# A change to a kernel

A Trainium2 kernel in Tile. Each change is traced through the code before it is run; then its result is given, and at the end why.

## The inputs

From the reference program:

~~~python
D_MODEL = 1024
BATCH = 1
SEQ = 256
DEPTH = 2
F32 = jnp.float32
CTX_LEN = 256
GRID_W = 64
HEAD_DIM = 64
GROUP_WIDTH = D_MODEL // 4
BLOCK = 128
NORM_EPS = 1e-6
ROPE_BASE = 10000.0
SWA_HEADS = GROUP_WIDTH // HEAD_DIM
SWA_KV_HEADS = SWA_HEADS // 2
WINDOW = 128
RET_HEADS = GROUP_WIDTH // HEAD_DIM
RET_CHUNK = 128
DIFF_HEADS = GROUP_WIDTH // HEAD_DIM
DIFF_DIM = HEAD_DIM // 2
LRU_WIDTH = GROUP_WIDTH
LRU_BLOCKS = 4
LRU_BLOCK = LRU_WIDTH // LRU_BLOCKS
CONV_WIDTH = 4
LRU_C = 8.0
D_FF = 2816
N_EXPERTS = 8
TOP_K = 2
D_FF_EXPERT = 3584
PROJ_WIDTHS = (
    SWA_HEADS * HEAD_DIM, SWA_KV_HEADS * HEAD_DIM, SWA_KV_HEADS * HEAD_DIM,
    RET_HEADS * HEAD_DIM, RET_HEADS * HEAD_DIM, RET_HEADS * HEAD_DIM, RET_HEADS * HEAD_DIM,
    DIFF_HEADS * 2 * DIFF_DIM, DIFF_HEADS * 2 * DIFF_DIM, DIFF_HEADS * HEAD_DIM,
    LRU_WIDTH, LRU_WIDTH)
D_IN = sum(PROJ_WIDTHS)
kernel_name = 'hybrid_parallel_heads_dit_block'
~~~

The reference program's inputs, by name, type and shape:

~~~text
x: float32 [1, 256, 1024]
c: float32 [1, 1024]
ctx: float32 [1, 256, 1024]
c_ctx: float32 [1024]
w_ada: float32 [2, 1024, 6144]
b_ada: float32 [2, 6144]
g_norm1: float32 [2, 1024]
g_norm2: float32 [2, 1024]
w_in: float32 [2, 1024, 2816]
w_out: float32 [2, 1024, 1024]
attn_sink: float32 [2, 4]
ret_decay_logit: float32 [2, 2, 4]
ret_gn: float32 [2, 256]
diff_lambda: float32 [2, 4, 32]
diff_gn: float32 [2, 256]
conv_w: float32 [2, 4, 256]
conv_b: float32 [2, 256]
lru_wa: float32 [2, 2, 4, 64, 64]
lru_ba: float32 [2, 2, 256]
lru_wx: float32 [2, 2, 4, 64, 64]
lru_bx: float32 [2, 2, 256]
lru_lambda: float32 [2, 2, 256]
ffn_w1: float32 [1, 1024, 2816]
ffn_w3: float32 [1, 1024, 2816]
ffn_w2: float32 [1, 2816, 1024]
moe_router: float32 [1, 1024, 8]
moe_w1: float32 [1, 8, 1024, 3584]
moe_w3: float32 [1, 8, 1024, 3584]
moe_w2: float32 [1, 8, 3584, 1024]
final_norm: float32 [1024]
~~~

## The kernel

This version passes the check below. Parts that the changes do not touch are left out, as marked.

~~~python
import math
from contextlib import ExitStack, nullcontext
import numpy as np
import concourse.bass as bass
import concourse.tile as tile
from concourse import mybir
F32 = mybir.dt.float32
F32R = mybir.dt.float32r
I32 = mybir.dt.int32
U32 = mybir.dt.uint32
AF = mybir.ActivationFunctionType
ALU = mybir.AluOpType
AX = mybir.AxisListType
PSUM = bass.MemoryType.PSUM
P = 128
D = 1024
KT = D // P
NL = 256
NT = 512
HD = 64
WINDOW = 128
EPS = 1e-6
FF = 2816
NF = FF // P
HF = NF // 2
NE = 8
FE = 3584
NCH = FE // 512
CAPS = ((128,), (128, 64), (128,), (128,), (64,), (64,), (64,), (64,))
SHORT = ((64,), (128, 64), (128,), (64,), (64,), (64,), (64,), (64,))
ORDER = ((0, 7), (4, 3), (1, 1), (4, 4), (1, 1), (5, 4), (1, 1), (5, 3), (2, 7), (6, 1), (1, 1), (6, 4), (1, 1),
         (6, 2), (3, 7), (7, 2), (1, 1), (7, 3), (1, 1), (7, 2))
ORDER_SHORT = ((0, 3), (1, 1), (0, 3), (2, 1), (0, 1), (3, 2), (1, 1), (3, 3), (2, 1), (3, 2), (4, 1), (1, 1), (4, 3),
               (2, 1), (4, 3), (1, 1), (5, 3), (2, 1), (5, 3), (1, 1), (5, 1), (6, 2), (2, 1), (6, 3), (1, 1), (6, 2),
               (7, 1), (2, 1), (7, 3), (1, 1), (7, 1), (2, 1), (7, 2))
OVER = tuple(sum(c) for c in CAPS)
def paired(caps):
    return caps == (64,)
NEG = -1e30
GELU_C = math.sqrt(2.0 / math.pi)
_LC = {}
# ... lines 42 to 50 left out
NCST = _off
_TA = {n: i * P for i, n in enumerate(("ident", "ones", "half", "r64", "r32"))}
NTA = P * len(_TA)
_TR = {n: i * P for i, n in enumerate(("iota", "iota64", "fold"))}
NTR = P * len(_TR)
NTS = P + 32
_TM = {"ma": 0, "mb": P, "cosA": 256, "sinA": 512, "cosR": 768, "sinR": 1024, "cosD": 1280, "sinD": 1536}
NTM = 1792
TICKS = (((0,) * 8, 0, 1, 1), ((0,) * 8, 0, 1, 2))
class Net:
    def __init__(self, ctx, tc, I, out):
# ... lines 62 to 64 left out
        self.const = ctx.enter_context(tc.tile_pool(name="const", bufs=1))
        self.cst = self.const.tile([P, NCST], F32, name="cst")
        self.tab = self.const.tile([P, NTA], F32, name="tab")
        self.X = self.const.tile([P, KT, NT], F32, name="X")
        self.mod = [self.const.tile([P, 48, 2], F32, name=f"mod{l}") for l in range(2)]
        self.amp = [[self.const.tile([P, KT, 2], F32, name=f"amp{l}{i}") for i in range(2)] for l in range(2)]
        self.sc = self.const.tile([P, KT, 32], F32, name="sc")
# ... lines 72 to 82 left out
    def acopy(self, o, i):
        self.nc.scalar.activation(o, i, AF.Copy)
    def nm(self, s):
        self.uid += 1
        return f"{s}_{self.uid}"
    def c(self, name, l=0, i=None, n=1):
        o, w = _LC[l, name]
        return self.cst[:, o:o + w] if i is None else self.cst[:, o + i:o + i + n]
    def t(self, name, n=P):
        if name in _TR:
            return self.tabr[:, _TR[name]:_TR[name] + n]
        return self.tab[:, _TA[name]:_TA[name] + n]
    def stile(self, tag, dt, base, i):
        n = self.nr[i]
        self.nr[i] += 1
        more = self.extra[1 + i] if self.extra else 0
        own = n % (base + more) >= base
        pool, bufs, t = (self.extra[0], more, tag + "x") if own else (self.stream, base, tag)
        return pool, dict(tag=t, bufs=bufs)
    def dq(self):
        self.ndq += 1
        return self.nc.scalar if self.ndq <= 8 and self.ndq % 2 else self.nc.sync
    def raw(self, src, n=2048):
        if self.ring:
            t = self.ring[self.nr[0] % len(self.ring)]
            self.nr[0] += 1
        else:
            pool, kw = self.stile("raw", F32, 3, 0)
            t = pool.tile([P, 2048], F32, name=self.nm("raw"), **kw)
        self.dq().dma_start(t[:, :n], src)
        return t
    def wtile(self, name):
        pool, kw = self.stile("w", F32R, 3, 1)
        return pool.tile([P, 2048], F32R, name=self.nm(name), **kw)
# ... lines 117 to 133 left out
    def weights(self, src, n=2048, step=1024):
        return self.split(self.raw(src, n), n, step)
    def to_parts(self, hi, lo, src):
        self.nc.scalar.activation(hi, src, AF.Copy)
        return self.nc.vector.tensor_sub(lo, src, hi.bitcast(F32))
    def mm3(self, out, lhi, llo, rhi, rlo, first, last):
        mm = self.nc.tensor.matmul
        mm(out, llo, rhi, start=first, stop=False)
        mm(out, lhi, rlo, start=False, stop=False)
        mm(out, lhi, rhi, start=False, stop=last)
    def silu_c(self):
        nc = self.nc
        nc.vector.memset(self.sc, 0.0)
        cc = self.c("c")
        th = self.const.tile([P, 16], F32, name="thc")
        nc.scalar.activation(th, cc, AF.Tanh, scale=0.5)
        nc.vector.scalar_tensor_tensor(th, th, 1.0, cc, ALU.add, ALU.mult)
        nc.vector.tensor_scalar(self.sc[:, :, 0:2], th.rearrange("p (k s) -> p k s", s=2), 0.5, None, ALU.mult)
    def scratch(self, pool, bufs):
        return lambda name: pool.tile([P, 512], F32, tag="t", name=self.nm(name), bufs=bufs)
    def ada(self, l, g, scratch):
        nc = self.nc
        st = {}
        def step(k):
            if k == 0:
                st["ps"] = self.ps.tile([P, 512], F32, tag="ada", name=self.nm("ada"), bufs=1)
            w = self.raw(self.I["ada"][l, g, k])
            for j in range(4):
                nc.tensor.matmul(st["ps"][32 * j:32 * j + 32, :], self.sc[:, k, :], w[:, j * 512:(j + 1) * 512],
                                 start=k == 0, stop=k == KT - 1)
        def last():
            sb = scratch()("adas")
            nc.scalar.activation(sb, st["ps"], AF.Copy)
            pt = self.ps.tile([P, 512], F32, tag="tp", name=self.nm("adat"))
# ... lines 168 to 181 left out
    def ada_first(self, b, scratch):
        nc = self.nc
        ps = self.ps.tile([P, 512], F32, tag="ada", name=self.nm("ada"), bufs=1)
# ... lines 185 to 191 left out
        pt = self.ps.tile([P, 512], F32, tag="tp", name=self.nm("adat"))
        for c in range(4):
            nc.tensor.transpose(pt[:, c * P:(c + 1) * P], sb[:, c * P:(c + 1) * P], self.t("ident"))
        r = self.const.tile([P, 4, 2], F32, tag="rs", name=self.nm("adar"), bufs=2)
# ... lines 196 to 203 left out
    def tick(self, n=1):
        for _ in range(n):
            if self.bg:
                self.bg.pop(0)()
    def mcol(self, l, i, k, s):
        return self.mod[l][:, i * 8 + k, s:s + 1]
    def squares(self, k, n, pool):
        nc = self.nc
        sq = pool("nsq" if k else "nacc")
        nc.scalar.activation(sq[:, :n], self.X[:, k, :n], AF.Square)
        if k:
            nc.vector.tensor_add(self.acc[:, :n], self.acc[:, :n], sq[:, :n])
        else:
            self.acc = sq
    def rstd(self, n, pool):
        return self.inv_rms(self.acc, n, 1.0 / D, 1, pool)
    def inv_rms(self, sq, n, scale, halves, pool):
# ... lines 221 to 224 left out
        pc = self.ps.tile([P, 512], F32, tag="tp", name=self.nm("nms"))
        for t in range(nt):
            nc.tensor.matmul(pc[:, t * halves:(t + 1) * halves], sq[:, t * P:(t + 1) * P], cols, start=True, stop=True)
        r = self.const.tile([P, 8], F32, tag="rs", name=self.nm("rs"), bufs=2)
        nc.scalar.activation(r[:, :nt * halves], pc[:, :nt * halves], AF.Sqrt, bias=self.c("eps"), scale=scale)
        nc.vector.reciprocal(r[:, :nt * halves], r[:, :nt * halves])
        pr = self.ps.tile([P, 512], F32, tag="tp", name=self.nm("nrb"))
# ... lines 232 to 240 left out
        return pr
    def modulate(self, l, i, n, hhi, hlo, r, k, tmp):
        nc = self.nc
        y = tmp()
        for s in range(n // NL):
            c = slice(s * NL, (s + 1) * NL)
            a, b = self.amp[l][i][:, k, s:s + 1], self.mcol(l, 3 * i, k, s)
            nc.vector.scalar_tensor_tensor(y[:, c], self.X[:, k, c], a, r[:, c], ALU.mult, ALU.mult)
            nc.scalar.activation(hhi[:, k, c], y[:, c], AF.Identity, bias=b)
            nc.vector.scalar_tensor_tensor(hlo[:, k, c], y[:, c], b, hhi[:, k, c].bitcast(F32), ALU.add, ALU.subtract)
    def mixers(self, l, r=None):
# ... lines 252 to 254 left out
        with ExitStack() as cx:
            mp = cx.enter_context(tc.tile_pool(name=f"mix{l}", bufs=1))
            hhi = self.hp.tile([P, KT, NT], F32R, tag="hhi", name=f"hhi{l}")
            hlo = self.hp.tile([P, KT, NT], F32R, tag="hlo", name=f"hlo{l}")
            self.tm = mp.tile([P, NTM], F32, name=f"tm{l}")
            bd = mp.tile([P, 8, P], F32, name=f"bd{l}")
            self.mp = mp
            mk = {"o": lambda: mp.tile([P, KT, NT], F32, tag="o", name=self.nm("o")),
                  "V": lambda: mp.tile([P, 4, 640], F32, tag="V", name=self.nm("V"))}
# ... lines 264 to 301 left out
            def proj(w, i, n):
                hi, lo = w[i]
                ps = self.ps.tile([P, 512], F32, tag="mm", name=self.nm("pp"))
                for k in range(KT):
                    s = slice(k * P, (k + 1) * P)
                    self.mm3(ps[:, :n], hi[:, s], lo[:, s], hhi[:, k, :n], hlo[:, k, :n], k == 0, k == KT - 1)
                return ps
            def pair(j, n):
                w = self.weights(I["win"][l, j])
                self.tick(TICKS[l][0][j])
                return [proj(w, i, n) for i in range(2)]
# ... lines 313 to 328 left out
            ohi = self.hp.tile([P, KT, NT], F32R, tag="hhi", name=f"ohi{l}")
            olo = self.hp.tile([P, KT, NT], F32R, tag="hlo", name=f"olo{l}")
            for k in range(KT):
                self.to_parts(ohi[:, k, :nq], olo[:, k, :nq], o[:, k, :nq])
            for j in range(4):
                w = self.weights(I["wout"][l, j])
                for i in range(2):
                    m = 2 * j + i
                    hi, lo = w[i]
                    ps = self.ps.tile([P, 512], F32, tag="mm", name=self.nm("po"))
# ... lines 339 to 347 left out
    def vproj(self, l, ch, hhi, hlo):
        nc = self.nc
        mm = nc.tensor.matmul
        pv = [self.ps.tile([P, 512], F32, tag=t, name=self.nm("pv")) for t in ("mm", "mm", "sc", "sc")]
        for k0 in range(0, KT, 2):
            if k0 % 4 == 0:
                w = self.weights(self.I["winv"][l, ch, k0 // 4], 1280, 640)
            V = yield
# ... lines 356 to 363 left out
        for tt in range(4):
            nc.scalar.activation(V[:, tt, ch * 320:(ch + 1) * 320], pv[tt][:, :320], AF.Copy)
        yield
    def residual(self, l, i, m, ps, n):
        for s in range(n // NL):
            sl = slice(s * NL, (s + 1) * NL)
            self.nc.vector.scalar_tensor_tensor(self.X[:, m, sl], ps[:, sl], self.mcol(l, i, m, s),
                                                self.X[:, m, sl], ALU.mult, ALU.add)
    SLOTS = dict(qk=10, a=8, p=5, pt=3, n=3, hn=2)
    def T(self, name, tag="a"):
        return self.mp.tile([P, 520], F32, tag=tag, name=self.nm(name), bufs=self.SLOTS[tag])[:, :512]
    def S(self, name, n=1, bufs=4):
        return self.mp.tile([P, n], F32, tag=f"s{n}", name=self.nm(name), bufs=bufs)
    def softplus_neg(self, out, z, n):
        nc = self.nc
        w = self.mp.tile([P, 5, n], F32, tag="spn", name=self.nm("spn"), bufs=2)
# ... lines 380 to 394 left out
    def small(self, l):
        nc, mp = self.nc, self.mp
        r = {}
        sp2 = mp.tile([P, 2, 4], F32, name=f"sp2{l}")
# ... lines 399 to 402 left out
        hb = mp.tile([P, 8], F32, name=f"hb{l}")
# ... lines 404 to 406 left out
        lg = mp.tile([P, 4, 8], F32, name=f"lg{l}")
# ... lines 408 to 412 left out
        lam = mp.tile([P, 4], F32, name=f"lam{l}")
        dl2 = mp.tile([P, 2, 32], F32, name=f"dl2{l}")
# ... lines 415 to 422 left out
        gn = mp.tile([P, 4], F32, name=f"gn{l}")
# ... lines 424 to 427 left out
    def decay(self, h, lg, dist):
        nc = self.nc
        dpos, dneg, dl = dist
        W = []
# ... lines 432 to 444 left out
    def tmv(self, name):
        return self.tm[:, _TM[name]:_TM[name] + NL]
    def rope(self, ps, n, scale, kind, rot):
        nc = self.nc
        q = self.T("rp", "qk")
        nc.scalar.activation(q[:, :n], ps[:, :n], AF.Copy, scale=scale)
        pr = self.ps.tile([P, 512], F32, tag="tp", name=self.nm("rot"))
        nc.tensor.matmul(pr[:, :NL], self.t(rot), q[:, :NL], start=True, stop=True)
        m = self.T("rm", "n")
        nc.vector.tensor_mul(m[:, :NL], pr[:, :NL], self.tmv("sin" + kind))
        nc.vector.tensor_mul(q[:, :NL], q[:, :NL], self.tmv("cos" + kind))
        nc.vector.tensor_add(q[:, :NL], q[:, :NL], m[:, :NL])
        return q
    def silu_in(self, ps, n):
        nc = self.nc
        g = self.T("sg", "qk")
        nc.scalar.activation(g[:, :n], ps[:, :n], AF.Tanh, scale=0.5)
        nc.vector.scalar_tensor_tensor(g[:, :n], g[:, :n], 1.0, ps[:, :n], ALU.add, ALU.mult)
        return g
    def gelu_in(self, ps, n):
        nc = self.nc
        y, z = self.T("gy"), self.T("gz", "n")
        nc.scalar.activation(y[:, :n], ps[:, :n], AF.Copy)
        nc.scalar.activation(z[:, :n], ps[:, :n], AF.Square)
        nc.vector.tensor_scalar(z[:, :n], z[:, :n], 0.044715, 1.0, ALU.mult, ALU.add)
        nc.vector.tensor_mul(z[:, :n], z[:, :n], y[:, :n])
        nc.scalar.activation(z[:, :n], z[:, :n], AF.Tanh, scale=GELU_C)
        nc.vector.scalar_tensor_tensor(y[:, :n], z[:, :n], 1.0, y[:, :n], ALU.add, ALU.mult)
        return y
    def lru_in(self, l, j, ps):
        nc = self.nc
        xp = self.mp.tile([P, 520], F32, tag="a", name=self.nm("xp"), bufs=self.SLOTS["a"])
# ... lines 477 to 487 left out
    def lru(self, l, j, u, gl, bd, cols, o, full):
# ... lines 489 to 491 left out
        for d in range(2):
            th = []
            for g in range(2):
                ps = self.ps.tile([P, 512], F32, tag="sc", name=self.nm("gate"))
# ... lines 496 to 523 left out
    def head_rstd(self, y, n):
        nc = self.nc
        sq = self.T("hq", "hn")
        nc.scalar.activation(sq[:, :n], y[:, :n], AF.Square)
        return self.inv_rms(sq, n, 1.0 / HD, 2, lambda name: self.T(name, "n"))
    def transpose_p(self, ps, nk):
        nc = self.nc
        out = []
        for i0 in range(0, nk, 2):
            pt = self.ps.tile([P, 512], F32, tag="tp", name=self.nm("ptp"))
# ... lines 534 to 541 left out
    def blocks(self, full):
        return [(0, 0, 4), (P, 0, 4)] + ([(2 * P, NL, 2), (3 * P, NL, 2)] if full else [])
    def pv(self, po, q0, k0, nk, pts, V, vcols):
        for i in range(nk):
            for hd, vcol in enumerate(vcols):
                c = (2 * (i % 2) + hd) * P
                self.nc.tensor.matmul(po[hd * HD:(hd + 1) * HD, q0:q0 + P], V[:, k0 // P + i, vcol:vcol + HD],
                                      pts[i // 2][:, c:c + P], start=i == 0, stop=i == nk - 1)
    def diff(self, l, q, k, V, cols, o, full):
        nc = self.nc
        n = NT if full else NL
        for j in range(2):
            po = self.ps.tile([P, 512], F32, tag="acc", name=self.nm("do"), bufs=1)
            for q0, k0, nk in self.blocks(full):
                w = nk * P
                pw = []
                for h in (2 * j, 2 * j + 1):
                    pm = []
                    mx = self.S("mx", 8, 6)
                    for m in range(2):
                        r = (h % 2) * HD + 32 * m
                        ps = self.ps.tile([P, 512], F32, tag="sc", name=self.nm("ds"))
# ... lines 564 to 583 left out
    def swa(self, l, q, k, V, cols, o, full):
# ... lines 585 to 587 left out
        for j in range(2):
            po = self.ps.tile([P, 512], F32, tag="acc", name=self.nm("ao"), bufs=1)
            r = j * HD
            for bi, (q0, k0, nk) in enumerate(self.blocks(full)):
                w = nk * P
                pw = []
                for h in (2 * j, 2 * j + 1):
                    ps = self.ps.tile([P, 512], F32, tag="sc", name=self.nm("as"))
# ... lines 596 to 614 left out
    def retention(self, l, q, k, g, V, cols, o, full):
# ... lines 616 to 622 left out
        for j in range(2):
            po = self.ps.tile([P, 512], F32, tag="acc", name=self.nm("ro"), bufs=1)
            for h in (2 * j, 2 * j + 1):
                r = (h % 2) * HD
                W = self.decay(h, cols["lg"], dist)
                self.tick(TICKS[l][2])
                for qs, keys in [(0, ((0, 0), (1, 0), (2, 1), (3, 1)))] + ([(NL, ((2, 0), (3, 0)))] if full else []):
                    for i, (kt, tb) in enumerate(keys):
                        if i % 2 == 0:
                            ps = self.ps.tile([P, 512], F32, tag="sc", name=self.nm("rs"))
# ... lines 633 to 646 left out
    def ffn(self, l):
        nc, I = self.nc, self.I
        with self.tc.tile_pool(name="ffn", bufs=1) as fp:
            hhi = self.hp.tile([P, KT, NT], F32R, tag="hhi", name="fhhi")
            hlo = self.hp.tile([P, KT, NT], F32R, tag="hlo", name="fhlo")
# ... lines 652 to 660 left out
            for hf in range(2):
                uhi = fp.tile([P, HF, NT], F32R, tag="uhi", name=f"uhi{hf}")
                ulo = fp.tile([P, HF, NT], F32R, tag="ulo", name=f"ulo{hf}")
                f = 0
                while f < HF:
                    nf = 2 if f == 0 else 1
                    w = [self.weights(I["ffn13"][hf * HF + f + i]) for i in range(nf)]
                    pss = [[self.ps.tile([P, 512], F32, tag=t, name=self.nm("pf")) for t in ("mm", "sc")] for _ in range(nf)]
# ... lines 669 to 675 left out
                    for i in range(nf):
                        u = fp.tile([P, NT], F32, tag="u", name=self.nm("u"), bufs=2)
# ... lines 678 to 682 left out
                for m in range(KT):
                    w = self.weights(I["ffn2"][hf, m], HF * P)
                    ps = self.ps.tile([P, 512], F32, tag=("mm", "sc")[m % 2], name=self.nm("pf2"))
# ... lines 686 to 694 left out
    def route_start(self, l):
        nc, rp = self.nc, self.rp
        st = self.rt = {}
        mk = st["mk"] = lambda name, shape, dt=F32: rp.tile(shape, dt, name=name)
# ... lines 699 to 703 left out
        def step(half):
# ... lines 705 to 708 left out
            pt = self.ps.tile([P, 512], F32, tag="ada", name=self.nm("sht"), bufs=1)
# ... lines 710 to 714 left out
            pb = self.ps.tile([P, 512], F32, tag="ada", name=self.nm("shr"), bufs=1)
# ... lines 716 to 723 left out
    def route_step(self, l, m):
        nc, st = self.nc, self.rt
        x = self.X[:, m, :NL]
        if m == 0:
            st["lg"] = [self.ps.tile([P, 512], F32, tag="tp", name=self.nm("lgt")) for _ in range(2)]
            st["zt"] = [self.ps.tile([P, 512], F32, tag=t, name=self.nm("zt"), bufs=n)
# ... lines 730 to 739 left out
        for tt in range(2):
# ... lines 741 to 743 left out
    def route(self, l):
        nc, st = self.nc, self.rt
        mk = st["mk"]
        tab = st["tab"]
        upper, io8 = tab[:, :P], tab[:, P:P + 8]
        ps = self.ps.tile([P, 512], F32, tag="mm", name=self.nm("rss"))
        for tt in range(2):
            nc.tensor.matmul(ps[:, tt:tt + 1], st["acc"][:, tt * P:(tt + 1) * P], self.t("ones", 1), start=True, stop=True)
        rs = st["rs"] = mk("rrs", [P, 2])
        nc.scalar.activation(rs, ps[:, :2], AF.Sqrt, bias=self.c("eps"), scale=1.0 / D)
        nc.vector.reciprocal(rs, rs)
        M = mk("M", [P, 2, NE])
        gate = mk("gate", [P, 2, NE])
        T2 = range(2)
        lg, mx, fx, w, oh = ([mk(f"{n}{tt}", sh) for tt in T2] for n, sh in (
            ("lgt", [P, NE]), ("mx", [P, 8]), ("fx", [P, 8]), ("w", [P, 4]), ("oh", [P, 2, NE])))
        ix = [mk(f"ix{tt}", [P, 8], U32) for tt in T2]
        for tt in T2:
            nc.vector.scalar_tensor_tensor(lg[tt], st["lg"][tt][:, :NE], rs[:, tt:tt + 1], st["bias"], ALU.mult, ALU.add)
            nc.vector.max(mx[tt], lg[tt])
            nc.vector.max_index(ix[tt], mx[tt], lg[tt])
            nc.vector.tensor_copy(fx[tt], ix[tt])
            nc.vector.tensor_scalar(oh[tt][:, 1], io8, fx[tt][:, 1:2], None, ALU.is_equal)
            nc.vector.scalar_tensor_tensor(M[:, tt], io8, fx[tt][:, 0:1], oh[tt][:, 1], ALU.is_equal, ALU.add)
        ps = self.ps.tile([P, 512], F32, tag="mm", name="cnt")
        MM = M.rearrange("p t e -> p (t e)")
        nc.tensor.matmul(ps[:, 0:16], upper, MM, start=True, stop=True)
        nc.tensor.matmul(ps[:, 16:32], self.t("ones"), MM, start=True, stop=True)
        pm = mk("pm", [P, 2, NE])
        nc.vector.tensor_scalar(pm, M, -4096.0, 4096.0, ALU.mult, ALU.add)
        self.rows(0, M[:, :, 0])
        nc.vector.tensor_add(pm, pm, ps[:, 0:16].rearrange("p (t e) -> p t e", t=2))
        nc.vector.tensor_add(pm[:, 1], pm[:, 1], ps[:, 16:24])
        tot = mk("tot", [P, 2, NE])
        nc.vector.tensor_copy(tot.rearrange("p t e -> p (t e)"), ps[:, 16:32])
        st["top"], st["fx"] = (mx, oh, w), fx
        st["lists"] = tot, pm, gate
        self.spos, self.sgate = ([[v[:, tt, 0:1]] for tt in T2] for v in (pm, gate))
    def rows(self, half, after):
        nc, st = self.nc, self.rt
        late = st["mk"](f"late{half}", [P, 2])
        nc.vector.scalar_tensor_tensor(late, after, 0.0, st["rs"], ALU.mult, ALU.add)
        for tt in range(2):
            xs = self.X[:, 4 * half:4 * half + 4, NL + tt * P:NL + (tt + 1) * P]
            zt = st["zt"][2 * tt + half].rearrange("p (k c) -> p k c", k=4)
            ins = nc.vector.scalar_tensor_tensor(xs, zt, late[:, tt:tt + 1], xs, ALU.mult, ALU.add)
        return ins
    def gates(self):
        nc, st = self.nc, self.rt
        T2 = range(2)
        mx, oh, w = st["top"]
        gate = st["lists"][2]
        for tt in T2:
            nc.vector.tensor_sub(w[tt][:, 0:1], mx[tt][:, 1:2], mx[tt][:, 0:1])
            nc.scalar.activation(w[tt][:, 1:2], w[tt][:, 0:1], AF.Exp)
            nc.vector.tensor_scalar(w[tt][:, 2:3], w[tt][:, 1:2], 1.0, None, ALU.add)
            nc.vector.reciprocal(w[tt][:, 2:3], w[tt][:, 2:3])
            nc.vector.tensor_mul(w[tt][:, 3:4], w[tt][:, 1:2], w[tt][:, 2:3])
            nc.vector.tensor_scalar(oh[tt][:, 0], st["tab"][:, P:P + 8], st["fx"][tt][:, 0:1], w[tt][:, 2:3],
                                    ALU.is_equal, ALU.mult)
            nc.vector.scalar_tensor_tensor(gate[:, tt], oh[tt][:, 1], w[tt][:, 3:4], oh[tt][:, 0], ALU.mult, ALU.add)
    def rank(self):
        nc, st = self.nc, self.rt
        mk, tab = st["mk"], st["tab"]
        io8, low = tab[:, P:P + 8], tab[:, P + 8:P + 16]
        over, short = tab[:, P + 16:P + 24], tab[:, P + 24:P + 32]
        tot, pm, gate = st["lists"]
        key, cmp, rank = mk("key", [P, NE]), mk("cmp", [P, NE, NE]), mk("rank", [P, NE])
        nc.vector.tensor_scalar(key, low, 1e-3, None, ALU.mult)
        ln = mk("len", [P, NE])
        nc.vector.tensor_add(ln, tot[:, 0], tot[:, 1])
        nc.vector.tensor_add(key, key, ln)
        kf = key.unsqueeze(1).to_broadcast([P, NE, NE])
        ke = key.unsqueeze(2).to_broadcast([P, NE, NE])
        nc.vector.tensor_tensor(cmp, kf, ke, ALU.is_gt)
        nc.vector.reduce_sum(rank, cmp, AX.X)
        perm = mk("perm", [P, NE, NE])
        nc.vector.tensor_tensor(perm, rank.unsqueeze(1).to_broadcast([P, NE, NE]),
                                io8.unsqueeze(2).to_broadcast([P, NE, NE]), ALU.is_equal)
        def by_slot(name, v):
            tmp = mk(name + "_t", [P, NE, NE])
            nc.vector.tensor_mul(tmp, perm, v.unsqueeze(1).to_broadcast([P, NE, NE]))
            r = mk(name, [P, NE])
            nc.vector.reduce_sum(r, tmp, AX.X)
            return r
        order = by_slot("order", io8)
        count = by_slot("count", ln)
        self.oi, self.ci = mk("oi", [P, NE], I32), mk("ci", [P, NE + 2], I32)
        nc.vector.tensor_copy(self.oi, order)
        more = mk("more", [P, NE + 2])
        for c, v in ((NE + 1, short), (NE, over)):
            nc.vector.tensor_sub(more[:, :NE], count, v)
            nc.vector.tensor_scalar(more[:, :NE], more[:, :NE], 0.0, None, ALU.max)
            nc.vector.reduce_sum(more[:, c:c + 1], more[:, :NE], AX.X)
        nc.vector.tensor_copy(self.ci, more)
        self.rows(1, self.rt["lists"][1][:, :, 0])
        self.gates()
        for n, v, at in (("sp", pm, self.spos), ("sg", gate, self.sgate)):
            for tt in range(2):
                r = by_slot(f"{n}{tt}", v[:, tt])
                at[tt] += [r[:, q:q + 1] for q in range(1, NE)]
    def places(self, s, base, width):
        nc, mo = self.nc, self.mo
        G = mo.tile([P, 2, P], F32, tag="G", name=self.nm("G"), bufs=2)
        sp = mo.tile([P, 4], F32, tag="spb" if s == 1 else "sp", name=self.nm("spb"),
                     bufs=2 if s == 1 else 3)
        for tt in range(2):
            at = self.spos[tt][s]
            if base:
                nc.vector.tensor_scalar(sp[:, tt:tt + 1], at, float(-base), None, ALU.add)
                at = sp[:, tt:tt + 1]
            nc.vector.tensor_scalar(G[:, tt], self.t("iota" if width == P else "iota64"), at, None, ALU.is_equal)
        return G, sp
    def gather(self, s, base, width, first=False, whole=False):
        nc, mo, aux = self.nc, self.mo, self.aux
        big = "b" if s == 1 else ""
        G, sp = self.places(s, base, width)
        GT = mo.tile([P, NL], F32R, tag="GT" + big, name=self.nm("GT"), bufs=2 if big else 3)
        if whole:
            xs = [mo.tile([P, KT, 64], F32, tag="xn", name=self.nm("xn"), bufs=2)]
        else:
            xs = [mo.tile([P, KT, P], F32R, tag=f"x{i}{big}{width if big else ''}", name=self.nm("xg"),
                          bufs=1 if big else 2) for i in range(2 if width == P else 1)]
        nk = 512 // width
        for part in range(KT // nk):
            pool, tag = (self.hpp, "h") if part and first else (aux, "x")
            px = pool.tile([P, 512], F32, tag=tag, name=self.nm("px"))
            for k in range(nk):
                kk = part * nk + k
                for tt in range(2):
                    nc.tensor.matmul(px[:, k * width:(k + 1) * width], self.X[:, kk, NL + tt * P:NL + (tt + 1) * P],
                                     G[:, tt, :width], start=tt == 0, stop=tt == 1)
            v = px.rearrange("p (k c) -> p k c", k=nk)
            sl = slice(part * nk, (part + 1) * nk)
            if whole:
                self.acopy(xs[0][:, sl], v)
            elif width == P:
                self.to_parts(xs[0][:, sl], xs[1][:, sl], v)
            else:
                self.to_parts(xs[0][:, sl, :64], xs[0][:, sl, 64:], v)
        pt = aux.tile([P, 512], F32, tag="x", name=self.nm("gt"))
        for tt in range(2):
            nc.tensor.transpose(pt[:, tt * P:(tt + 1) * P], G[:, tt], self.t("ident"))
        for tt in range(2):
            nc.tensor.matmul(pt[:, NL:NL + 1], G[:, tt], self.sgate[tt][s], start=tt == 0, stop=tt == 1)
        self.acopy(GT, pt[:, :NL])
        nc.vector.tensor_copy(sp[:, 2:3], pt[:, NL:NL + 1])
        return xs, GT, sp[:, 2:3]
    def combine(self, l, n, y, GT, gc, last=False):
        nc, mo = self.nc, self.mo
        yh = mo.tile([P, 512], F32R, tag="yh", name=self.nm("yh"), bufs=2)
        yl = mo.tile([P, 512], F32R, tag="yl", name=self.nm("yl"), bufs=2)
        nc.scalar.activation(yh, y, AF.Copy, scale=gc)
        nc.vector.scalar_tensor_tensor(yl, y, gc, yh.bitcast(F32), ALU.mult, ALU.subtract)
        for m2 in range(2):
            pool, tag = (self.hpp, "h") if last else (self.aux, "x")
            pc = pool.tile([P, 512], F32, tag=tag, name=self.nm("pc"))
            for i in range(2):
                m = 2 * m2 + i
                ms = slice(m * P, (m + 1) * P)
                nc.tensor.matmul(pc[:, i * NL:(i + 1) * NL], yl[:, ms], GT, start=True, stop=False)
                nc.tensor.matmul(pc[:, i * NL:(i + 1) * NL], yh[:, ms], GT, start=False, stop=True)
            for i in range(2):
                self.residual(l, 5, 4 * n + 2 * m2 + i, pc[:, i * NL:(i + 1) * NL], NL)
    def combine_pair(self, l, y, GT, gc, last=False):
        nc, mo = self.nc, self.mo
        yh = mo.tile([P, 512], F32R, tag="yh", name=self.nm("yh"), bufs=2)
        yl = mo.tile([P, 512], F32R, tag="yl", name=self.nm("yl"), bufs=2)
        nc.scalar.activation(yh, y, AF.Copy, scale=gc)
        nc.vector.scalar_tensor_tensor(yl, y, gc, yh.bitcast(F32), ALU.mult, ALU.subtract)
        for n in range(2):
            r = slice(n * 64, (n + 1) * 64)
            for m2 in range(2):
                pool, tag = (self.hpp, "h") if last else (self.aux, "x")
                pc = pool.tile([P, 512], F32, tag=tag, name=self.nm("pc"))
# ... lines 919 to 925 left out
    def part(self, expert, j, i):
        if isinstance(expert, int) and (j, i) in self.pre:
            return self.pre.pop((j, i))
        return self.raw(self.I["moe"][expert, j, i])
    def up_pair(self, expert, j, kh, x, ps):
        mm = self.nc.tensor.matmul
        ws = [self.part(expert, j, 2 * wi + kh) for wi in range(2)]
        for kk in range(4):
            for wi in range(2):
                mm(ps[64 * wi:64 * wi + 64], x[:, 4 * kh + kk], ws[wi][:, kk * 512:(kk + 1) * 512],
                   start=kh + kk == 0, stop=kh == 1 and kk == 3)
    def hidden_pair(self, a):
        nc, mo = self.nc, self.mo
        pt = self.hpp.tile([P, 512], F32, tag="h", name=self.nm("ht"))
        for i in range(4):
            nc.tensor.transpose(pt[:, i * P:(i + 1) * P], a[:, i * P:(i + 1) * P], self.t("ident"))
        v = pt.rearrange("p (f w c) -> p f w c", f=4, w=2)
        h = mo.tile([P, 4, 64], F32, tag="hn", name=self.nm("hn"), bufs=2)
        nc.scalar.activation(h, v[:, :, 0], AF.Silu)
        nc.vector.tensor_mul(h, h, v[:, :, 1])
        return h
    def down_pair(self, expert, j, h, y):
        mm = self.nc.tensor.matmul
        ws = [self.part(expert, j, 4 + n) for n in range(2)]
        for f in range(4):
            for n in range(2):
                mm(y[64 * n:64 * n + 64], h[:, f], ws[n][:, f * 512:(f + 1) * 512],
                   start=j == 0 and f == 0, stop=j == NCH - 1 and f == 3)
    def up(self, expert, j, wi, kh, blocks, pss):
        mm = self.nc.tensor.matmul
        if kh == 0:
            pss += [self.hpp.tile([P, 512], F32, tag="h", name=self.nm("ph")) for _ in blocks]
        ws = self.split(self.part(expert, j, 2 * wi + kh))
        for ps, (xs, *_) in zip(pss, blocks):
            todo = [(x, i, kk) for x in range(len(xs)) for i in range(2) for kk in range(4) if x + i < 2]
            todo.sort(key=lambda t: (t[2], t[0], -t[1]))
            for x, i, kk in todo:
                mm(ps, xs[x][:, 4 * kh + kk], ws[kk // 2][i][:, kk % 2 * 512:(kk % 2 + 1) * 512],
                   start=kh == 0 and (x, i, kk) == todo[0], stop=kh == 1 and (x, i, kk) == todo[-1])
    def hidden(self, acts):
        nc, mo = self.nc, self.mo
        parts = []
        for a in acts:
            pt = self.hpp.tile([P, 512], F32, tag="h", name=self.nm("ht"))
            hh = mo.tile([P, 4, P], F32R, tag="hh", name=self.nm("hh"), bufs=2)
            if len(a) == 1:
                for i in range(4):
                    nc.tensor.transpose(pt[:, i * P:(i + 1) * P], a[0][:, i * P:(i + 1) * P], self.t("ident"))
                hl = mo.tile([P, 4, P], F32R, tag="hl", name=self.nm("hl"), bufs=2)
                self.to_parts(hh, hl, pt.rearrange("p (f c) -> p f c", f=4))
                parts.append((hh, hl))
            else:
# ... lines 978 to 981 left out
                m = mo.tile([P, 256], F32, tag="nm", name=self.nm("nm"), bufs=1)
# ... lines 983 to 986 left out
        return parts
    def down(self, expert, j, n, parts, y, first, last):
        mm = self.nc.tensor.matmul
        ws = self.split(self.part(expert, j, 4 + n))
        for b, hs in enumerate(parts):
            yn = y(b)
            todo = [(x, i, f) for x in range(len(hs)) for i in range(2) for f in range(4) if x + i < 2]
            todo.sort(key=lambda t: (t[2], t[0], -t[1]))
            for x, i, f in todo:
                mm(yn, hs[x][:, f], ws[f // 2][i][:, f % 2 * 512:(f % 2 + 1) * 512],
                   start=first and (x, i, f) == todo[0], stop=last and (x, i, f) == todo[-1])
    def ytile(self):
        return self.yp.tile([P, 512], F32, tag="y", name=self.nm("y"))
    def slots(self, l, steps, order, caps, base=0, first=False):
        nc, mo = self.nc, self.mo
        state, todo = {}, None
        def start(s):
            if s not in state:
                state[s] = dict(blocks=[self.gather(s, base + b * P, w, first and not state, paired(caps[s]))
                                        for b, w in enumerate(caps[s])])
        def hidden(todo):
            s, j, acts = todo
            return s, j, self.hidden_pair(acts) if paired(caps[s]) else self.hidden(acts)
        def finish(todo, n):
            s, j, parts = todo
            st = state[s]
            if paired(caps[s]):
                if n:
                    return
                if j == 0:
                    st["y"] = self.ytile()
                self.down_pair(order[s], j, parts, st["y"])
                if j == NCH - 1:
                    self.combine_pair(l, st["y"], *st["blocks"][0][1:], last=s == steps[-1][0])
                return
            if len(st["blocks"]) == 1:
                if j == n == 0:
                    st["y"] = [self.ytile() for _ in range(2)]
                self.down(order[s], j, n, parts, lambda b: st["y"][n], j == 0, j == NCH - 1)
                if j == NCH - 1:
                    self.combine(l, n, st["y"][n], *st["blocks"][0][1:], last=s == steps[-1][0])
                return
            ys = []
            def temp(b):
                ys.append(self.ytile())
                return ys[b]
            if j == n == 0:
                st["acc"] = [mo.tile([P, D], F32, tag="yacc", name=self.nm("yacc"), bufs=2) for _ in parts]
            self.down(order[s], j, n, parts, temp, True, True)
            for acc, y, b in zip(st["acc"], ys, st["blocks"]):
                c = acc[:, n * 512:(n + 1) * 512]
                if j == 0:
                    nc.vector.tensor_copy(c, y)
                else:
                    nc.vector.tensor_add(c, c, y)
                if j == NCH - 1:
                    self.combine(l, n, c, *b[1:])
        for i, (s, j) in enumerate(steps):
# ... lines 1045 to 1050 left out
            if paired(caps[s]):
                ps = self.hpp.tile([P, 512], F32, tag="h", name=self.nm("ph"))
# ... lines 1053 to 1057 left out
                a = mo.tile([P, 512], F32, tag="act", name=self.nm("act"), bufs=4)
# ... lines 1059 to 1070 left out
            for ps, b in zip(pss, blocks):
                a = mo.tile([P, 512], F32, tag="act", name=self.nm("act"), bufs=4)
# ... lines 1073 to 1079 left out
            for a, ps, b in zip(acts, pss, blocks):
                if len(b[0]) > 1:
                    nc.vector.tensor_mul(a[0], a[0], ps)
                else:
                    a.append(mo.tile([P, 512], F32, tag="act", name=self.nm("act"), bufs=4))
# ... lines 1085 to 1095 left out
    def experts(self, cx, l, ps):
        nc, tc = self.nc, self.tc
        pool = lambda name, bufs, **kw: cx.enter_context(tc.tile_pool(name=name, bufs=bufs, **kw))
        mo = self.mo = pool("moe", 1, reuse_waits="tile")
        self.extra = (mo, 6, 1)
        mk = lambda tag, bufs, shape, dt: mo.tile(shape, dt, tag=tag, name=self.nm("first"), bufs=bufs)
        mk("G", 2, [P, 2, P], F32)
        mk("GT", 3, [P, NL], F32R)
        mk("sp", 3, [P, 4], F32)
        self.ring = [mo.tile([P, 2048], F32, name=self.nm("raw")) for _ in range(6)]
        self.ring += [self.stream.tile([P, 2048], F32, tag="raw", name=self.nm("raw"), bufs=3) for _ in range(3)]
# ... lines 1107 to 1112 left out
        self.tabr = mo.tile([P, NTR], F32, name="tabr2")
        mk("wx", 1, [P, 2048], F32R)
        nc.sync.dma_start(self.tabr, self.I["tabr"])
        self.rank()
# ... lines 1117 to 1120 left out
        order = {0: 0}
        for s in range(1, NE):
            order[s] = nc.values_load(self.oi[0:1, s:s + 1], engines=[mybir.EngineType.SP], min_val=0, max_val=NE - 1)
        def all_slots(caps, chunks):
            steps = []
            nxt = [0] * NE
            for e, n in chunks:
                steps += [(e, nxt[e] + i) for i in range(n)]
                nxt[e] += n
            assert nxt == [NCH] * NE
            self.pre = dict(pre)
            self.slots(l, steps, order, caps, first=True)
            self.finish()
        long = nc.values_load(self.ci[0:1, NE + 1:NE + 2], min_val=0, max_val=2 * NL)
        with tc.If(long > 0) as c:
            all_slots(CAPS, ORDER)
        with c.Else():
            all_slots(SHORT, ORDER_SHORT)
        more = nc.values_load(self.ci[0:1, NE:NE + 1], min_val=0, max_val=2 * NL)
        with tc.If(more > 0):
            for s in range(NE):
                n = nc.values_load(self.ci[0:1, s:s + 1], min_val=0, max_val=NL)
                with tc.If(n > 0):
                    self.slots(l, [(s, j) for j in range(NCH)], order, ((P,),) * NE, OVER[s])
            self.finish()
    def finish(self):
        nc, mo = self.nc, self.mo
        mk = lambda name: mo.tile([P, 2, NL], F32, tag="act", name=self.nm(name), bufs=4)
        pc = self.ytile()
        for k in range(0, KT, 2):
            sq = mk("fq")
            nc.scalar.activation(sq, self.X[:, k:k + 2, :NL], AF.Square)
            if k == 0:
                d = self.const.tile([P, 8], F32, tag="rs", name=self.nm("rs"), bufs=2)
                nc.scalar.activation(d[:, :1], sq[:, 0, :1], AF.Sqrt)
            for i in range(2):
                nc.tensor.matmul(pc[:, :NL], self.t("ones"), sq[:, i], start=k + i == 0, stop=k + i == KT - 1)
        r = mk("fr")[:, 0]
        nc.scalar.activation(r, pc[:, :NL], AF.Sqrt, bias=self.c("eps"), scale=1.0 / D)
        nc.vector.reciprocal(r, r)
        for k in range(0, KT, 2):
            o = mk("fo")
            for i in range(2):
                nc.vector.scalar_tensor_tensor(o[:, i], self.X[:, k + i, :NL], self.c("final", 0, k + i), r,
                                               ALU.mult, ALU.mult)
            nc.sync.dma_start(self.out[:, k:k + 2], o)
def backbone(ctx, tc, I, out, stop=None, dump=None):
    net = Net(ctx, tc, I, out)
    net.rp = ctx.enter_context(tc.tile_pool(name="route", bufs=1))
    net.stream = ctx.enter_context(tc.tile_pool(name="stream", bufs=2))
    p = ExitStack()
    net.ps = p.enter_context(tc.tile_pool(name="psg", bufs=2, space=PSUM))
    with tc.tile_pool(name="hp", bufs=1) as net.hp:
# ... lines 1174 to 1192 left out
def _feat(v, n):
    return np.ascontiguousarray(np.asarray(v).reshape(n, P).T)
def _constants():
    f = np.float32
    i = np.arange(P)
    tab = np.zeros((P, NTA), f)
    tr = np.zeros((P, NTR), f)
    ts = np.zeros((P, NTS), f)
    tab[:, _TA["ident"]:][:, :P] = np.eye(P)
    tab[:, _TA["ones"]:][:, :P] = 1.0
    tab[:, _TA["half"]:][:, :2] = (i[:, None] // HD) == np.arange(2)[None, :]
    ts[:, :P] = i[:, None] < i[None, :]
    tr[:, _TR["iota"]:][:, :P] = i[None, :]
    for name, d in (("r64", 64), ("r32", 32)):
        r = np.zeros((P, P), f)
        for o in range(P):
            if o % d < d // 2:
                r[o + d // 2, o] = -1.0
            else:
                r[o - d // 2, o] = 1.0
        tab[:, _TA[name]:][:, :P] = r
    tr[:, _TR["iota64"]:][:, :P] = i[None, :] % 64
    tr[:, _TR["fold"]:][:, :64] = i[:, None] % 64 == np.arange(64)[None, :]
    ts[:, P:P + 8] = np.arange(8)
    ts[:, P + 8:P + 16] = [1e7, 700, 600, 500, 400, 300, 200, 100]
    ts[:, P + 16:P + 24] = OVER
    ts[:, P + 24:] = [sum(b) if b != a else 1024 for a, b in zip(CAPS, SHORT)]
    tm = np.zeros((P, NTM), f)
    tm[:, _TM["ma"]:][:, :P] = np.where(i[None, :] <= i[:, None], 0.0, NEG)
    tm[:, _TM["mb"]:][:, :P] = np.where(i[None, :] >= i[:, None], 0.0, NEG)
    def put(name, ang, rep):
        tm[:, _TM["cos" + name]:][:, :NL] = np.tile(np.cos(ang).astype(f).T, (rep, 1))
        tm[:, _TM["sin" + name]:][:, :NL] = np.tile(np.sin(ang).astype(f).T, (rep, 1))
    def axial(dim):
        row = np.repeat(np.arange(NL // 64, dtype=f), 64)
        col = np.tile(np.arange(64, dtype=f), NL // 64)
        n = dim // 4
        inv = (f(10000.0) ** (-np.arange(n, dtype=f) / f(n))).astype(f)
        return np.concatenate([row[:, None] * inv, col[:, None] * inv], axis=-1)
# ... lines 1232 to 1237 left out
    dist = np.stack([np.maximum(dl, 0), np.maximum(-dl, 0), dl], axis=1).astype(f)
    return tab, tr, ts, tm, dist
def layout(inputs):
    a = {k: np.asarray(v) for k, v in inputs.items()}
# ... lines 1242 to 1246 left out
    def put(l, name, v):
        o, w = _LC[l, name]
        cst[:, o:o + w] = v
# ... lines 1250 to 1307 left out
def kernel(**inputs):
# ... lines 1309 to 1312 left out
    for name, v in layout(inputs).items():
        arrays[f"in_{name}"] = v
        I[name] = nc.dram_tensor(f"in_{name}", v.shape, mybir.dt.from_np(v.dtype), kind="ExternalInput").ap()
    out = nc.dram_tensor("out_0", (P, KT, NL), F32, kind="ExternalOutput").ap()
# ... lines 1317 to 1322 left out
~~~

## The check

Each version is built for the chip and then run in the instruction-level simulator with its race detector on. The run must end, and the outputs must be finite and agree with the reference within bounds. A version can fail by a data race, a semaphore race, a deadlock, NaN or inf, wrong values, a read of memory that it has not written, or a refusal by the build. The simulator fills memory that was never written with NaN and refuses most reads of bytes that still belong to an earlier tile. Tile gives a tile its slot at its first write; tiles of one tag take their slots in the order in which the code first writes them, while other ready work may be reordered; a deadlock over slots is found when the kernel is built.

## Change 1, to the kernel above

~~~diff
--- before.py
+++ after.py
@@ -769,16 +769,25 @@
         MM = M.rearrange("p t e -> p (t e)")
         nc.tensor.matmul(ps[:, 0:16], upper, MM, start=True, stop=True)
         nc.tensor.matmul(ps[:, 16:32], self.t("ones"), MM, start=True, stop=True)
+        tot = mk("tot", [P, 2, NE])
+        nc.vector.tensor_copy(tot.rearrange("p t e -> p (t e)"), ps[:, 16:32])
+        ln = mk("len", [P, NE])
+        nc.vector.tensor_add(ln, tot[:, 0], tot[:, 1])
+        long = mk("long", [P, NE + 1])
+        nc.vector.scalar_tensor_tensor(long[:, :NE], ln, 64.0, tab[:, P + 24:P + 32], ALU.is_gt, ALU.mult)
+        nc.vector.reduce_sum(long[:, NE:], long[:, :NE], AX.X)
+        self.long = mk("longi", [P, 1], I32)
+        nc.vector.tensor_copy(self.long, long[:, NE:])
         pm = mk("pm", [P, 2, NE])
         nc.vector.tensor_scalar(pm, M, -4096.0, 4096.0, ALU.mult, ALU.add)
         self.rows(0, M[:, :, 0])
         nc.vector.tensor_add(pm, pm, ps[:, 0:16].rearrange("p (t e) -> p t e", t=2))
         nc.vector.tensor_add(pm[:, 1], pm[:, 1], ps[:, 16:24])
-        tot = mk("tot", [P, 2, NE])
-        nc.vector.tensor_copy(tot.rearrange("p t e -> p (t e)"), ps[:, 16:32])
         st["top"], st["fx"] = (mx, oh, w), fx
-        st["lists"] = tot, pm, gate
-        self.spos, self.sgate = ([[v[:, tt, 0:1]] for tt in T2] for v in (pm, gate))
+        self.rows(1, pm[:, :, 0])
+        st["lists"] = ln, pm, gate
+        self.oi, self.ci = mk("oi", [P, NE], I32), mk("ci", [P, NE + 1], I32)
+        st["by"] = {n: mk(n, [P, NE]) for n in ("sp0", "sp1", "sg0", "sg1")}
     def rows(self, half, after):
         nc, st = self.nc, self.rt
         late = st["mk"](f"late{half}", [P, 2])
@@ -804,14 +813,12 @@
             nc.vector.scalar_tensor_tensor(gate[:, tt], oh[tt][:, 1], w[tt][:, 3:4], oh[tt][:, 0], ALU.mult, ALU.add)
     def rank(self):
         nc, st = self.nc, self.rt
-        mk, tab = st["mk"], st["tab"]
-        io8, low = tab[:, P:P + 8], tab[:, P + 8:P + 16]
-        over, short = tab[:, P + 16:P + 24], tab[:, P + 24:P + 32]
-        tot, pm, gate = st["lists"]
-        key, cmp, rank = mk("key", [P, NE]), mk("cmp", [P, NE, NE]), mk("rank", [P, NE])
+        mk, tab = lambda name, shape: self.mo.tile(shape, F32, tag=name, name=self.nm(name)), st["tab"]
+        io8, low, over = tab[:, P:P + 8], tab[:, P + 8:P + 16], tab[:, P + 16:P + 24]
+        ln, pm, gate = st["lists"]
+        key, rank = mk("key", [P, NE]), mk("rank", [P, NE])
+        cmp = mk("cmp", [P, NE, NE])
         nc.vector.tensor_scalar(key, low, 1e-3, None, ALU.mult)
-        ln = mk("len", [P, NE])
-        nc.vector.tensor_add(ln, tot[:, 0], tot[:, 1])
         nc.vector.tensor_add(key, key, ln)
         kf = key.unsqueeze(1).to_broadcast([P, NE, NE])
         ke = key.unsqueeze(2).to_broadcast([P, NE, NE])
@@ -821,27 +828,26 @@
         nc.vector.tensor_tensor(perm, rank.unsqueeze(1).to_broadcast([P, NE, NE]),
                                 io8.unsqueeze(2).to_broadcast([P, NE, NE]), ALU.is_equal)
         def by_slot(name, v):
-            tmp = mk(name + "_t", [P, NE, NE])
+            tmp = mk("cmp", [P, NE, NE])
             nc.vector.tensor_mul(tmp, perm, v.unsqueeze(1).to_broadcast([P, NE, NE]))
-            r = mk(name, [P, NE])
+            r = st["by"].get(name) or mk(name, [P, NE])
             nc.vector.reduce_sum(r, tmp, AX.X)
             return r
-        order = by_slot("order", io8)
-        count = by_slot("count", ln)
-        self.oi, self.ci = mk("oi", [P, NE], I32), mk("ci", [P, NE + 2], I32)
-        nc.vector.tensor_copy(self.oi, order)
-        more = mk("more", [P, NE + 2])
-        for c, v in ((NE + 1, short), (NE, over)):
-            nc.vector.tensor_sub(more[:, :NE], count, v)
-            nc.vector.tensor_scalar(more[:, :NE], more[:, :NE], 0.0, None, ALU.max)
-            nc.vector.reduce_sum(more[:, c:c + 1], more[:, :NE], AX.X)
-        nc.vector.tensor_copy(self.ci, more)
-        self.rows(1, self.rt["lists"][1][:, :, 0])
-        self.gates()
-        for n, v, at in (("sp", pm, self.spos), ("sg", gate, self.sgate)):
+        nc.vector.tensor_copy(self.oi, by_slot("order", io8))
+        for n, v, at in (("sp", pm, self.spos),):
             for tt in range(2):
                 r = by_slot(f"{n}{tt}", v[:, tt])
                 at[tt] += [r[:, q:q + 1] for q in range(1, NE)]
+        self.gates()
+        for n, v, at in (("sg", gate, self.sgate),):
+            for tt in range(2):
+                r = by_slot(f"{n}{tt}", v[:, tt])
+                at[tt] += [r[:, q:q + 1] for q in range(1, NE)]
+        more = mk("more", [P, NE + 1])
+        nc.vector.tensor_sub(more[:, :NE], by_slot("count", ln), over)
+        nc.vector.tensor_scalar(more[:, :NE], more[:, :NE], 0.0, None, ALU.max)
+        nc.vector.reduce_sum(more[:, NE:], more[:, :NE], AX.X)
+        nc.vector.tensor_copy(self.ci, more)
     def places(self, s, base, width):
         nc, mo = self.nc, self.mo
         G = mo.tile([P, 2, P], F32, tag="G", name=self.nm("G"), bufs=2)
@@ -1001,6 +1007,10 @@
         nc, mo = self.nc, self.mo
         state, todo = {}, None
         def start(s):
+            if len(self.spos[0]) == 1 and state:
+                self.rank()
+            if s not in order:
+                order[s] = nc.values_load(self.oi[0:1, s:s + 1], engines=[mybir.EngineType.SP], min_val=0, max_val=NE - 1)
             if s not in state:
                 state[s] = dict(blocks=[self.gather(s, base + b * P, w, first and not state, paired(caps[s]))
                                         for b, w in enumerate(caps[s])])
@@ -1113,14 +1123,10 @@
         self.tabr = mo.tile([P, NTR], F32, name="tabr2")
         mk("wx", 1, [P, 2048], F32R)
         nc.sync.dma_start(self.tabr, self.I["tabr"])
-        self.rank()
         ps.close()
         self.yp = pool("yp", 4, space=PSUM, reuse_waits="tile")
         self.hpp = pool("hpp", 3, space=PSUM, reuse_waits="tile")
         self.aux = pool("aux", 1, space=PSUM, reuse_waits="tile")
-        order = {0: 0}
-        for s in range(1, NE):
-            order[s] = nc.values_load(self.oi[0:1, s:s + 1], engines=[mybir.EngineType.SP], min_val=0, max_val=NE - 1)
         def all_slots(caps, chunks):
             steps = []
             nxt = [0] * NE
@@ -1129,10 +1135,12 @@
                 nxt[e] += n
             assert nxt == [NCH] * NE
             self.pre = dict(pre)
-            self.slots(l, steps, order, caps, first=True)
+            lists = self.rt["lists"]
+            self.spos, self.sgate = ([[v[:, tt, 0:1]] for tt in range(2)] for v in lists[1:])
+            self.slots(l, steps, {0: 0}, caps, first=True)
             self.finish()
-        long = nc.values_load(self.ci[0:1, NE + 1:NE + 2], min_val=0, max_val=2 * NL)
-        with tc.If(long > 0) as c:
+        long = nc.values_load(self.long[0:1, 0:1], min_val=0, max_val=NE + 2)
+        with tc.If(long > 2) as c:
             all_slots(CAPS, ORDER)
         with c.Else():
             all_slots(SHORT, ORDER_SHORT)
@@ -1141,7 +1149,7 @@
             for s in range(NE):
                 n = nc.values_load(self.ci[0:1, s:s + 1], min_val=0, max_val=NL)
                 with tc.If(n > 0):
-                    self.slots(l, [(s, j) for j in range(NCH)], order, ((P,),) * NE, OVER[s])
+                    self.slots(l, [(s, j) for j in range(NCH)], {0: 0}, ((P,),) * NE, OVER[s])
             self.finish()
     def finish(self):
         nc, mo = self.nc, self.mo
@@ -1216,7 +1224,7 @@
     ts[:, P:P + 8] = np.arange(8)
     ts[:, P + 8:P + 16] = [1e7, 700, 600, 500, 400, 300, 200, 100]
     ts[:, P + 16:P + 24] = OVER
-    ts[:, P + 24:] = [sum(b) if b != a else 1024 for a, b in zip(CAPS, SHORT)]
+    ts[:, P + 24:] = [3] + [1] * (NE - 1)
     tm = np.zeros((P, NTM), f)
     tm[:, _TM["ma"]:][:, :P] = np.where(i[None, :] <= i[:, None], 0.0, NEG)
     tm[:, _TM["mb"]:][:, :P] = np.where(i[None, :] >= i[:, None], 0.0, NEG)
~~~

### Trace

1. The diff, hunk by hunk.
- `route`: moves `tot` and `len` up. Adds `long` [P,9] and `self.long` (I32) in pool `rp`. Moves `rows(1, ...)` here. Allocates `self.oi`, `self.ci` [P,9] and `st["by"]` (sp0, sp1, sg0, sg1). Drops `spos`/`sgate`.
- `rank` head: `mk` now allocates from `self.mo` with `tag=name`. The pool has bufs=1.
- `rank` tail: `tmp` shares tag "cmp". The order is now order, sp, `gates()`, sg, count. `ci` has 9 columns.
- `slots.start`: calls `rank()` lazily and loads `order[s]` on demand.
- `experts`: removes the early `rank()` and the order loads. `all_slots` resets `spos`/`sgate`. The branch is now `long > 2`. The overflow pass gets `{0: 0}`.
- `_constants`: columns P+24.. become [3,1,1,1,1,1,1,1].

2. Does the new branch condition pick SHORT only when it fits? `long[:, :NE] = (ln > 64) * weight`, summed over experts.
- The weights add up to 3+7 = 10, which matches `max_val=NE + 2`.
- Expert 0 always ranks first, since its key gains 1e7·1e-3 = 1e4. SHORT gives slot 0 a capacity of 64, and expert 0 above 64 scores 3, which selects CAPS.
- SHORT slot 3 holds 64. Three other experts above 64 also score 3 and select CAPS.
- With two or fewer such experts, slots 1 (192) and 2 (128) take them, at the same capacities as CAPS and OVER.
The condition is equivalent to the old one. All operands are SBUF on VectorE, and `tot` is copied from `ps[:, 16:32]` before `len` reads it.

3. Does `rows(1, pm[:, :, 0])` read PSUM legally at its new place? It reads `st["zt"]`, allocated in `route_step`, before `ps.close()`. `pm` is complete by then. `st["rs"]` was written earlier in `route`. Each instruction that reads `zt` has it as its one PSUM input. The old call also came before `ps.close()`, so moving it earlier breaks no lifetime.

4. When does `rank()` run now? The condition is `if len(self.spos[0]) == 1 and state:`.
- In `all_slots(CAPS, ORDER)` the lists are reset to length 1, and `state` starts as `{}`.
- The first step is (0, 0). At the first `start(0)`, `state` is empty, so the condition is false.
- `0 in order`, so no load happens. `0 not in state`, so `self.gather(0, 0, 128, ...)` is traced at once.
- Only a later `start` finds `state` non-empty and calls `rank()`.
The lines that call `start` are left out. Whatever they call first, that first call has an empty `state` and gathers without `rank()`.

5. What does that first gather read?
- `places` reads `self.spos[tt][0]`, which is `pm[:, tt, 0:1]`. `route` wrote it, so this read is sound.
- The end of `gather` issues `nc.tensor.matmul(pt[:, NL:NL + 1], G[:, tt], self.sgate[tt][s], start=tt == 0, stop=tt == 1)`.
- For s = 0, `self.sgate[tt][0]` is `gate[:, tt, 0:1]`, taken from `lists[1:]` = (pm, gate).
The question is who has written `gate` by then.

6. The writers of `gate`. `route` only allocates it: `gate = mk("gate", [P, 2, NE])`. The single write is the last line of `gates()`: `scalar_tensor_tensor(gate[:, tt], oh[tt][:, 1], w[tt][:, 3:4], oh[tt][:, 0], ...)`.
- The only printed call of `self.gates()` is inside `rank`, both before and after the change.
- In the passing code `rank()` ran before any branch, so `gate` was complete.
- After the change, `gates()` is traced after the first gather, inside the same branch.
- The matmul of step 5 therefore reads `gate` with no earlier writer in program order, and the later write is ordered behind that read.
- The hunk that removes `self.rank()` shows its neighbours: the `tabr` DMA before it and `ps.close()` and the pools after it. Neither calls `gates()`. An unseen call elsewhere would have been redundant in the passing code.
TensorE reads 128 partitions × 1 column of a tile that nothing has written.

7. Does the Else branch avoid it? `all_slots(SHORT, ORDER_SHORT)` resets the lists again, starts with (0, 0) and gathers slot 0 at width 64 with `whole=True`. The `sgate` matmul lies outside the `whole` cases and runs as well. At run time only one branch executes. In the Else branch the write traced in the If branch has not run. Both paths read unwritten `gate`, on every schedule and for any routing.

8. Where does the value go? `nc.vector.tensor_copy(sp[:, 2:3], pt[:, NL:NL + 1])` yields `gc`. If the read returns the NaN fill, the one-hot `G` does not mask it, because 0·NaN is NaN. All 128 rows of `gc` become NaN. `combine` scales `yh` by `gc`, and `residual` adds the result into `X`, which `finish` writes to the output. The earliest event in this chain is the read of never-written SBUF. NaN is only its consequence.

9. Remaining places.
- Tag "cmp" with one slot: `cmp` is written, then read by `reduce_sum(rank, ...)`. Each `tmp` is written and reduced before the next one. All are VectorE in program order, so no slot cycle forms. `perm` has its own tag.
- `st["by"].get(name) or mk(...)` takes the truth value of a tile object. The Trainium skill does not say how that evaluates, so a refusal at build is possible here but not shown.
- `self.oi` is written at the start of the rank tail, before `values_load` for s ≥ 1 in the same `start`. `self.ci` is written in whichever branch runs, before `more` is loaded after the If/Else.
- In the overflow pass `spos` has length 8, its entries past the first pointing at `st["by"]` tiles in `rp` that both branches write. `rank()` is not repeated, and `order[s]` is reloaded in each `If` for s ≥ 1.
- The new `mo` tags add about 0.7 KiB per partition (cmp 256 B, perm 256 B, five of 32–36 B), while `rp` loses the `_t` tiles. The total cannot be formed from the printed lines.

10. Weighing. The certain fault is the slot-0 gather reading `gate[:, tt, 0:1]` before `gates()` has run, in both branches. A build refusal would come earlier, either from the truth test on a tile or from a tile read before it has a slot, but neither rests on a printed line. NaN in the output follows if the read is let through. The forecast is a failure by a read of memory never written.

Verdict before the run: it reads memory that it has not written, or goes out of bounds (chance of passing: 3 in 100).

### Result

The version read memory that it had not written, or went out of bounds.

~~~text
RuntimeError: Attempt to read data for sbuf tensor gate_7170 (id: 780) accessed memory that's uninitialized
~~~

## Trying a fix

Steps 5 and 6 found it: `gate_7170` in the message is the tile `gate`, which slot 0's gather reads through `self.sgate` before `gates()` runs. A repair must trace `gates()` ahead of the first gather's `sgate` matmul in both branches; `experts`, where `rank()` stood, serves both while ranking stays deferred.

~~~diff
--- before.py
+++ after.py
@@ -839,5 +839,4 @@
                 r = by_slot(f"{n}{tt}", v[:, tt])
                 at[tt] += [r[:, q:q + 1] for q in range(1, NE)]
-        self.gates()
         for n, v, at in (("sg", gate, self.sgate),):
             for tt in range(2):
@@ -1124,4 +1123,5 @@
         mk("wx", 1, [P, 2048], F32R)
         nc.sync.dma_start(self.tabr, self.I["tabr"])
+        self.gates()
         ps.close()
         self.yp = pool("yp", 4, space=PSUM, reuse_waits="tile")
~~~

Both columns of `gate` that the first gather reads now have a writer before the `If`, and the `sg` reductions in either branch read the same finished tile. The inputs of `gates()` all come from `route`, and no tile is added. The build already accepted the deferred `rank()`. The remaining risk is a second fault in the branches, such as a late `oi` or `ci` read or a race, that the first read hid. Chance of passing: 85 in 100.

The patched version passed the check.

The run confirms that `gates()` traced before the `If` gives the read its writer; it was not run on a chip. It exercised one of the two first-slot branches. The patch cures the fault and keeps `rank()` deferred, but gives up running the gate arithmetic after slot 0's gather. The end of `route` would serve too. Of the inputs of `gates()`, the table is not made in `route`: `tab = st["tab"]` only fetches it.

## Why change 1 failed

The deciding rule comes from the check: memory must be written before it is read, so the writer has to be traced ahead of the first reader. Before the change, `self.rank()` in `experts` ran ahead of the `If` and carried the gate arithmetic with it, which covered slot 0 in both branches.

By the code a chip would be harmed too (not run): stale SBUF bytes would become `gc` and scale expert 0's contribution to `X`.

The trace in hindsight. Steps 4 to 6 decided the case, and they hold. Step 6 rested on the left-out parts of `experts` holding no other call of `gates()`; the message bears it out. The build doubts of steps 9 and 10 are settled: the failing version was built and ran, so the truth test in `st["by"].get(name) or mk(name, [P, NE])`, the shared "cmp" tag and the space in `mo` were accepted. Step 8's NaN chain was not reached, because the simulator refused the read. The trace named no second fault, and the patched version showed none.

To carry over. When a setup function is deferred behind a condition, list every tile it writes, including those written by functions it calls, and check each against the reads traced before the condition first holds.
